# A change to a kernel

A Trainium2 kernel in Tile for eight cores. Each change is traced through the code before it is run; then its result is given, and at the end why.

## The inputs

From the reference program:

~~~python
D_MODEL = 1024
BATCH = 1
SEQ = 512
DEPTH = 1
CHUNK = 64
ATT_HEADS = 8
ATT_KV_HEADS = 2
HEAD_DIM = 64
WINDOW = 128
WIN_CHUNKS = WINDOW // CHUNK
ATT_WIDTH = ATT_HEADS * HEAD_DIM
KV_WIDTH = ATT_KV_HEADS * HEAD_DIM
SSD_INNER = D_MODEL
SSD_HEAD_DIM = 64
SSD_HEADS = SSD_INNER // SSD_HEAD_DIM
SSD_GROUPS = 2
SSD_STATE = 64
CONV_WIDTH = 4
SSD_CONV_DIM = SSD_INNER + 2 * SSD_GROUPS * SSD_STATE
DT_MIN = 0.001
DT_MAX = 0.1
N_EXPERT_GROUPS = 4
EXPERTS_PER_GROUP = 8
N_EXPERTS = N_EXPERT_GROUPS * EXPERTS_PER_GROUP
TOP_K_INNER = 2
D_FF_EXPERT = 256
PLE_DIM = 256
LN_EPS = 1e-5
RMS_EPS = 1e-5
DN_ALPHA = (2 * DEPTH) ** 0.25
DN_BETA = (8 * DEPTH) ** -0.25
NEG_INF = -1e30
IN_PROJ_DIM = ATT_WIDTH + 2 * KV_WIDTH + SSD_INNER + SSD_CONV_DIM + SSD_HEADS + 2 * D_MODEL
kernel_name = 'hybrid_swa_ssd_hmoe_deepnorm'
~~~

The reference program's inputs, by name, type and shape, before any split over the cores:

~~~text
x: bfloat16 [1, 512, 1024]
p: bfloat16 [1, 1, 512, 256]
ln0_w: bfloat16 [1024]
ln0_b: bfloat16 [1024]
w_in: bfloat16 [1, 1024, 5136]
b_gate: bfloat16 [1, 2, 1024]
conv_w: bfloat16 [1, 4, 1280]
conv_b: bfloat16 [1, 1280]
dt_bias: bfloat16 [1, 16]
a_log: bfloat16 [1, 16]
d_skip: bfloat16 [1, 16]
ssd_norm_w: bfloat16 [1, 1024]
sinks: bfloat16 [1, 8]
w_out_attn: bfloat16 [1, 512, 1024]
w_out_ssd: bfloat16 [1, 1024, 1024]
w_out: bfloat16 [1, 1024, 1024]
ln1_w: bfloat16 [1, 1024]
ln1_b: bfloat16 [1, 1024]
w_router_group: bfloat16 [1, 1024, 4]
b_router_group: bfloat16 [1, 4]
w_router_expert: bfloat16 [1, 1024, 32]
b_router_expert: bfloat16 [1, 32]
w_exp_gate: bfloat16 [1, 4, 8, 1024, 256]
w_exp_up: bfloat16 [1, 4, 8, 1024, 256]
w_exp_down: bfloat16 [1, 4, 8, 256, 1024]
w_ple: bfloat16 [1, 256, 1024]
w_ple_gate: bfloat16 [1, 1024, 1024]
b_ple_gate: bfloat16 [1, 1024]
ln2_w: bfloat16 [1, 1024]
ln2_b: bfloat16 [1, 1024]
~~~

## The kernel

This version passes the check below.

~~~python
import numpy as np
import ml_dtypes
from concourse import mybir
import concourse.bass as bass
BF = mybir.dt.bfloat16
F32 = mybir.dt.float32
AF = mybir.ActivationFunctionType
OP = mybir.AluOpType
AX = mybir.AxisListType
C8 = ("core_a", "core_b", "hbm")
GROUPS = [list(range(8))]
ALPHA = 2.0 ** 0.25
NEG = -1e30
CAP = 64
CAP2 = 32
PIECES = {(0, 1): 2, (0, 3): 2, (1, 1): 2, (1, 2): 1, (1, 3): 1}
def input_shard_spec():
    exp = (None, ("core_a", "core_b"), "hbm", None, None)
    return {
        "p": (None, None, C8, None),
        "b_gate": (None, None, C8),
        "dt_bias": (None, C8),
        "a_log": (None, C8),
        "d_skip": (None, C8),
        "sinks": (None, C8),
        "w_exp_gate": exp,
        "w_exp_up": exp,
        "w_exp_down": exp,
    }
def _consts():
    i = np.arange(128)
    ident = np.eye(128, dtype=np.float32)
    ustrict = (i[:, None] < i[None, :]).astype(np.float32)
    uincl = (i[:, None] <= i[None, :]).astype(np.float32)
    ones = np.ones((128, 384), np.float32)
    iota = np.broadcast_to(np.arange(CAP, dtype=np.float32), (128, CAP))
    maskneg = np.where(i[None, :] >= i[:, None], 0.0, NEG).astype(np.float32)
    sel = np.zeros((128, 4, 64), np.float32)
    for p in range(128):
        for b in range(4):
            sel[p, b, 4 * (p % 16) + b] = 1.0
    cb = np.concatenate([ident, uincl, ones, maskneg, ustrict, iota, sel.reshape(128, 256)], axis=1).astype(ml_dtypes.bfloat16)
    cf = np.concatenate([ident, np.roll(ident, 64, axis=1)], axis=1).astype(np.float32)
    q = np.arange(128)[:, None]
    j = np.arange(256)[None, :]
    dist = np.abs(128 + q - j).astype(np.float32)
    rel = j // 64 - q // 64
    valid = (rel == 1) | (rel == 2)
    ab = np.stack([np.where(valid, -(2.0 ** -(h + 1)) * dist, NEG) for h in range(8)]).astype(np.float32)
    par = np.stack([np.broadcast_to(np.array([1.0 - h % 2, h % 2], np.float32), (128, 2)) for h in range(8)])
    ab = np.concatenate([ab, par], axis=2).astype(np.float32)
    return cb, cf, ab
def kernel(tc, ins, outs):
    E = mybir.EngineType
    with tc.manual_schedule(engines={E.Activation, E.PE, E.DVE, E.SP}):
        _body(tc, ins, outs)
def _body(tc, ins, outs):
    nc = tc.nc
    pid = nc.partition_id()
    grp = nc.snap(pid // 4) if hasattr(nc, "snap") else pid // 4
    cb_np, cf_np, ab_np = _consts()
    cb_d = nc.inline_tensor(cb_np, name="c_bf")
    cf_d = nc.inline_tensor(cf_np, name="c_f32")
    ab_d = nc.inline_tensor(ab_np, name="c_ab")
    wpool_cm = tc.tile_pool(name="w", bufs=1)
    p1_cm = tc.tile_pool(name="ps1", bufs=1, space=bass.MemoryType.PSUM)
    pp_cm = tc.tile_pool(name="ps", bufs=7, space=bass.MemoryType.PSUM)
    with wpool_cm as W, pp_cm as PP, p1_cm as P1:
        def ps(name, shape=(128, 512), dt=F32):
            return PP.tile(list(shape), dt, tag="ps", name=name)
        def ps1(name, shape=(128, 512), dt=F32):
            return P1.tile(list(shape), dt, tag="ps1", name=name)
        share = {"rowx": "xx", "s3x": "wo", "r3x": "ws", "xsl": "pe", "sgx": "thx", "ax": "thb", "r2": "hT", "s3": "wp", "r3": "wa", "r4": "ws", "wed": "xx", "PTx": "pTs", "axT": "dg", "h2": "wg", "Pm": "MM", "PT": "LL", "xg": "sc",
                 "ysl": "rowm", "gs": "pe", "h1f": "pTs", "sg": "ho", "h1p": "dg", "sq": "qT", "yn": "kT",
                 "att": "xsT", "yw": "xdt", "s4": "sz", "pre": "thx", "s2": "thb", "h1b": "thz", "act": "Bt", "h1": "Gb", "ga": "rowm", "ex": "d1x",
                 "pu": "Ct", "h1c": "rsB", "gsc": "xp", "sgm": "zs"}
        def sb(name, shape, dt=BF):
            return W.tile(list(shape), dt, name=name, tag="t_" + share.get(name, name))
        xx = sb("xx", [128, 2, 4, 1024])
        x, xn = xx[:, 0], xx[:, 1]
        xv = ins["x"][0].rearrange("(b p) d -> p b d", p=128)
        cb = sb("cb", [128, cb_np.shape[1]])
        cf = sb("cf", [128, cf_np.shape[1]], F32)
        va = sb("va", [16, 128])
        vr = sb("vr", [34, 128])
        cbr = sb("cbr", [1, 256])
        srow = sb("srow", [1, 8])
        sd, ad, gd = nc.sync.dma_start, nc.scalar.dma_start, nc.gpsimd.dma_start
        rowv = lambda ap, k: ap.rearrange("(k p) -> k p", k=k)
        cw = ins["conv_w"][0]
        cbv = ins["conv_b"][0]
        ad(out=x[:, 0, :], in_=xv[:, 0, :])
        sd(out=cb[:, 0:128], in_=cb_d[:, 0:128])
        sd(out=x[:, 1, :], in_=xv[:, 1, :])
        ad(out=x[:, 2, :], in_=xv[:, 2, :])
        sd(out=va[0:8, :], in_=rowv(ins["ln0_w"][:], 8))
        sd(out=va[8:16, :], in_=rowv(ins["ln0_b"][:], 8))
        sd(out=x[:, 3, :], in_=xv[:, 3, :])
        nc.scalar.preload_act_table_set("natural_log_exp_and_others")
        sd(out=cb[:, 128:768], in_=cb_d[:, 128:768])
        sd(out=vr[0:4, :], in_=cw[:, bass.ds(pid * 128, 128)])
        sd(out=vr[4:8, :].rearrange("j (u c) -> j u c", u=2), in_=cw[:, 1024:1280].rearrange("j (u g c) -> j u g c", u=2, g=2)[:, :, bass.ds(grp, 1), :].squeeze(2))
        sd(out=srow[:, 0:2], in_=ins["dt_bias"][:, :])
        sd(out=srow[:, 2:4], in_=ins["a_log"][:, :])
        sd(out=srow[:, 4:6], in_=ins["d_skip"][:, :])
        sd(out=srow[:, 6:7], in_=ins["sinks"][:, :])
        sd(out=vr[8:10, :], in_=ins["b_gate"][0])
        sd(out=vr[10:18, :], in_=rowv(ins["ssd_norm_w"][0], 8))
        sd(out=vr[18:26, :], in_=rowv(ins["ln1_w"][0], 8))
        sd(out=vr[26:34, :], in_=rowv(ins["ln1_b"][0], 8))
        sd(out=cbr[:, 0:128], in_=cbv[bass.ds(pid * 128, 128)].unsqueeze(0))
        sd(out=cbr[:, 128:256].rearrange("o (u c) -> o u c", u=2), in_=cbv[1024:1280].rearrange("(o u g c) -> o u g c", o=1, u=2, g=2)[:, :, bass.ds(grp, 1), :].squeeze(2))
        ident, uincl, ones_b = (cb[:, 128 * j:128 * (j + 1)] for j in range(3))
        ux = cb[:, 128:640]
        maskneg, ustr = cb[:, 640:768], cb[:, 768:896]
        iota = cb[:, 896:896 + CAP]
        sel = cb[:, 896 + CAP:896 + CAP + 256].rearrange("p (b t) -> p b t", b=4)
        identf, swapf = (cf[:, 128 * j:128 * (j + 1)] for j in range(2))
        wi = ins["w_in"][0].rearrange("(k p) c -> p k c", p=128)
        wp = sb("wp", [128, 4, 8, 128])
        wx, wbc, wqk, wz = (wp[:, j] for j in range(4))
        wvd = sb("wvd", [128, 8, 66])
        wg = sb("wg", [128, 2, 8, 128])
        gd(out=wqk[:, :, 0:64], in_=wi[:, :, bass.ds(pid * 64, 64)])
        gd(out=wqk[:, :, 64:128], in_=wi[:, :, bass.ds(grp * 64 + 512, 64)])
        gd(out=wvd[:, :, 64:66], in_=wi[:, :, bass.ds(pid * 2 + 3072, 2)])
        gd(out=wvd[:, :, 0:64], in_=wi[:, :, bass.ds(grp * 64 + 640, 64)])
        gd(out=wx, in_=wi[:, :, bass.ds(pid * 128 + 1792, 128)])
        for u in range(2):
            gd(out=wbc[:, :, 64 * u:64 * u + 64], in_=wi[:, :, bass.ds(grp * 64 + 2816 + 128 * u, 64)])
        ab = sb("ab", [128, 258], F32)
        sd(out=ab[:], in_=ab_d[bass.ds(pid, 1)].squeeze(0))
        sd(out=cf[:], in_=cf_d[:, :])
        sd(out=cb[:, 768:], in_=cb_d[:, 768:])
        flight = []
        def big(out, in_, depth=3, after=None):
            i = nc.sync.dma_start(out=out, in_=in_)
            for j in ([flight[-depth]] if len(flight) >= depth else []) + ([after] if after is not None else []):
                tc.add_manual_dep(i.ins, j.ins.name, mybir.DependencyInfo(mybir.DependencyClass.Sync, mybir.DependencyReason.DATA), reason="bounded prefetch")
            flight.append(i)
        big(wz, wi[:, :, bass.ds(pid * 128 + 768, 128)])
        for j in range(2):
            big(wg[:, j], wi[:, :, bass.ds(pid * 128 + 3088 + 1024 * j, 128)])
        wa = sb("wa", [128, 4, 1024])
        big(wa[:], ins["w_out_attn"][0].rearrange("(r p) c -> p r c", p=128))
        ws = sb("ws", [128, 8, 1024])
        wsv = ins["w_out_ssd"][0].rearrange("(r p) c -> p r c", p=128)
        for j in range(4):
            big(ws[:, 2 * j:2 * j + 2], wsv[:, 2 * j:2 * j + 2])
        wo = sb("wo", [128, 8, 1024])
        wov = ins["w_out"][0].rearrange("(r p) c -> p r c", p=128)
        for j in range(4):
            big(wo[:, 2 * j:2 * j + 2], wov[:, 2 * j:2 * j + 2])
        xo = sb("xo", [128, 512])
        for c in range(2):
            cs = slice(512 * c, 512 * c + 512)
            hs = slice(64 * c, 64 * c + 64)
            gd(out=xo[hs, :], in_=ins["x"][0][bass.ds(pid * 64, 64), cs])
        wrb = sb("wrb", [128, 8, 36])
        gd(out=wrb[:, :, 0:4], in_=ins["w_router_group"][0].rearrange("(k p) c -> p k c", p=128))
        gd(out=wrb[:, :, 4:36], in_=ins["w_router_expert"][0].rearrange("(k p) c -> p k c", p=128))
        rb = sb("rb", [1, 36])
        gd(out=rb[:, 0:4], in_=ins["b_router_group"][:, :])
        gd(out=rb[:, 4:36], in_=ins["b_router_expert"][:, :])
        brow = sb("brow", [1, 1024])
        gd(out=brow[:], in_=ins["b_ple_gate"][0:1, :])
        po = sb("po", [64, 256])
        gd(out=po[:], in_=ins["p"][0, 0])
        names = ("ln0_w", "ln0_b", "ln1_w", "ln1_b", "ln2_w", "ln2_b")
        rows = {nm: sb("row_" + nm, [128, 512]) for nm in names[2:]}
        rowx = sb("rowx", [1, 4, 1024])
        rowz = sb("rowz", [1, 2, 1024])
        def load_rows():
            for j, nm in enumerate(names):
                gd(out=rowx[:, j, :] if j < 4 else rowz[:, j - 4, :], in_=ins[nm][:].unsqueeze(0) if j < 2 else ins[nm][0:1, :])
        cn = sb("cn", [128, 8], F32)
        nc.vector.memset(cn[:, 0:1], 1e-5)
        nc.vector.memset(cn[:, 1:2], -0.5)
        one5 = sb("one5", [128, 512])
        nc.vector.memset(one5[:], 1.0)
        xp = sb("xp", [128, 2, 516])
        nc.vector.memset(xp[:, :, 0:3], 0.0)
        def warm(name, n, pool=ps1):
            pw_ = pool("warm" + name)
            for _ in range(n):
                nc.tensor.matmul(pw_[:], one5[:, 0:128], one5[:], start=True, stop=True)
        def spread(j, pool, n=0):
            pr_ = pool("prow_%d" % j)
            for _ in range(n):
                nc.tensor.matmul(pr_[:], one5[:, 0:128], one5[:], start=True, stop=True)
            for c in range(2):
                nc.tensor.matmul(pr_[64 * c:64 * c + 64, :], ones_b[0:1, 0:64], (rowx[:, j] if j < 4 else rowz[:, j - 4])[:, 512 * c:512 * c + 512], start=True, stop=True, skip_group_check=True)
            return pr_
        def rstd_act(var_ap, out_ap, scale=1.0):
            nc.scalar.activation(out_ap, var_ap, AF.Ln, scale=scale, bias=cn[0:out_ap.shape[0], 0:1])
            nc.scalar.activation(out_ap, out_ap, AF.Exp, scale=-0.5)
        st0 = sb("st0", [128, 4, 2, 6], F32)
        mv0 = sb("mv0", [128, 4, 2], F32)
        rs0 = sb("rs0", [128, 4], F32)
        sa0 = sb("sa0", [128, 2], F32)
        hT = sb("hT", [128, 8, 512])
        vf = sb("vf", [128, 56], F32)
        def stats0(b):
            for c in range(2):
                nc.vector.bn_stats(st0[:, b, c, :], x[:, b, 512 * c:512 * c + 512])
            nc.vector.bn_aggr(mv0[:, b, :], st0[:, b].rearrange("p a c -> p (a c)"))
        warm("0", 13)
        pT = [ps("pT%d" % u, [128, 2, 512], BF) for u in range(4)]
        pva = ps1("pva", [128, 50], BF)
        def norm0(b):
            nc.vector.tensor_scalar(xn[:, b, :], x[:, b, :], mv0[:, b, 0:1], rs0[:, b:b + 1], OP.subtract, OP.mult)
        def trans0(b):
            for k in range(8):
                nc.tensor.transpose(pT[k // 2][:, k % 2, 128 * b:128 * b + 128], xn[:, b, 128 * k:128 * k + 128], ident)
        stats0(0)
        rstd_act(mv0[:, 0, 1:2], rs0[:, 0:1])
        nc.scalar.activation(xn[:, 2, :], x[:, 2, :], AF.Identity, accum_out=sa0[:, 0:1])
        stats0(1)
        norm0(0)
        rstd_act(mv0[:, 1, 1:2], rs0[:, 1:2])
        nc.scalar.activation(xn[:, 2, :], x[:, 2, :], AF.Square, accum_out=sa0[:, 1:2])
        nc.tensor.transpose(pva[:, 0:16], va[:], ident[0:16, 0:16])
        trans0(0)
        warm("a", 7, ps)
        stats0(3)
        nc.vector.tensor_copy(vf[:, 0:16], pva[:, 0:16])
        rstd_act(mv0[:, 3, 1:2], rs0[:, 3:4])
        nc.vector.tensor_scalar(mv0[:, 2, :], sa0[:], 1.0 / 1024, None, OP.mult)
        nc.vector.scalar_tensor_tensor(sa0[:, 0:1], mv0[:, 2, 0:1], mv0[:, 2, 0:1], mv0[:, 2, 1:2], OP.mult, OP.subtract)
        nc.vector.tensor_scalar(mv0[:, 2, 1:2], sa0[:, 0:1], -1.0, 0.0, OP.mult, OP.max)
        rstd_act(mv0[:, 2, 1:2], rs0[:, 2:3])
        norm0(1)
        trans0(1)
        norm0(3)
        trans0(3)
        norm0(2)
        trans0(2)
        warm("1", 9, ps)
        for k in range(8):
            src = pT[k // 2][:, k % 2, :]
            if k in (0, 1, 6):
                nc.scalar.activation(hT[:, k, :], src, AF.Identity, scale=vf[:, k:k + 1], bias=vf[:, 8 + k:9 + k])
            else:
                nc.vector.tensor_scalar(hT[:, k, :], src, vf[:, k:k + 1], vf[:, 8 + k:9 + k], OP.mult, OP.add)
        load_rows()
        nc.tensor.transpose(pva[:, 16:50], vr[:], ident[0:34, 0:34])
        nc.vector.tensor_copy(vf[:, 16:50], pva[:, 16:50])
        vfb = sb("vfb", [128, 16])
        nc.vector.tensor_copy(vfb[:], pva[:, 34:50])
        dg = sb("dg", [128, 2, 4, 128])
        for c in range(2):
            for j in range(4):
                nc.gpsimd.tensor_scalar(dg[:, c, j, :], ident, vf[:, 16 + 4 * c + j:17 + 4 * c + j], None, OP.mult)
        psr = ps1("psr", [128, 7])
        nc.tensor.matmul(psr[:], ones_b[0:1, :], srow[:, 0:7], start=True, stop=True)
        sv = sb("sv", [128, 8], F32)
        nc.vector.tensor_copy(sv[:, 0:2], psr[:, 0:2])
        nc.scalar.activation(sv[:, 2:4], psr[:, 2:4], AF.Exp)
        for h in range(2):
            nc.vector.tensor_scalar(sv[64 * h:64 * h + 64, 4:5], psr[64 * h:64 * h + 64, 4 + h:5 + h], 0.25, None, OP.mult)
        nc.vector.tensor_copy(sv[:, 6:7], psr[:, 6:7])
        def proj(name, w):
            pt = ps(name)
            for k in range(8):
                nc.tensor.matmul(pt[:], w[:, k, :], hT[:, k, :], start=(k == 0), stop=(k == 7))
            return pt
        pvd = ps("pvd", [128, 4, 66])
        for b in range(4):
            for k in range(8):
                nc.tensor.matmul(pvd[:, b, :], hT[:, k, 128 * b:128 * b + 128], wvd[:, k, :], start=(k == 0), stop=(k == 7))
        pqk = proj("pqk", wqk)
        d1 = sb("d1", [128, 4, 2], F32)
        d2 = sb("d2", [128, 4, 2], F32)
        d3 = sb("d3", [128, 4, 2], F32)
        dtt = sb("dtt", [128, 4, 2], F32)
        dts = sb("dts", [128, 4, 2], F32)
        dA = sb("dA", [128, 4, 2], F32)
        dAb = sb("dAb", [128, 2, 4, 2])
        nc.vector.tensor_tensor(d1[:], pvd[:, :, 64:66], sv[:, 0:2].unsqueeze(1).to_broadcast([128, 4, 2]), OP.add)
        nc.scalar.activation(d2[:], d1[:], AF.Abs)
        nc.scalar.activation(d3[:], d2[:], AF.Exp, scale=-1.0)
        nc.scalar.activation(d2[:], d3[:], AF.Ln, bias=1.0)
        nc.scalar.preload_act_table_set("exp_and_others")
        v = sb("v", [128, 4, 2, 64])
        for u in range(2):
            nc.vector.tensor_scalar(v[:, :, u, :], pvd[:, :, 0:64], ab[:, 256 + u:257 + u], None, OP.mult)
        nc.vector.scalar_tensor_tensor(dtt[:], d1[:], 0.0, d2[:], OP.max, OP.add)
        nc.vector.scalar_tensor_tensor(dA[:], dtt[:], -1.0, sv[:, 2:4].unsqueeze(1).to_broadcast([128, 4, 2]), OP.mult, OP.mult)
        nc.vector.tensor_copy(dAb[:, 0], dA[:])
        nc.vector.tensor_tensor(dAb[:, 1], dA[:], dAb[:, 0], OP.subtract)
        qT = sb("qT", [64, 512])
        kT = sb("kT", [64, 512])
        nc.scalar.activation(qT[:], pqk[0:64, :], AF.Copy)
        nc.vector.tensor_copy(kT[:], pqk[64:128, :])
        px = proj("px", wx)
        nc.scalar.activation(xp[:, 0, 3:515], px[:], AF.Copy)
        pac = ps1("pac", [128, 4, 2])
        for i in range(2):
            nc.tensor.matmul(pac[:], uincl, dAb[:, i], start=(i == 0), stop=False, skip_group_check=True)
        for c in range(3):
            for i in range(2):
                nc.tensor.matmul(pac[:, c + 1:4, :], ones_b, dAb[:, i, c:c + 1, :].to_broadcast([128, 3 - c, 2]), start=False, stop=(c == 2 and i == 1), skip_group_check=True)
        nac = sb("nac", [128, 4, 2], F32)
        nc.vector.tensor_scalar(nac[:], pac[:], -1.0, None, OP.mult)
        prow = [ps("prow0"), ps("prow1")]
        rowm = sb("rowm", [128, 2, 4, 128], F32)
        LL = sb("LL", [128, 2, 1280])
        offs = [0, 512, 896, 1152]
        def prow_mm(h):
            for c in range(4):
                for i in range(2):
                    nc.tensor.matmul(prow[h][:, 128 * c:512], dAb[:, i, c, h:h + 1].to_broadcast([128, 128]), ux[:, 0:512 - 128 * c], start=(c == 0 and i == 0), stop=(c == 3 and i == 1), skip_group_check=True)
        def rowmask(h):
            nc.vector.tensor_tensor(rowm[:, h], prow[h][:].rearrange("p (b l) -> p b l", b=4), maskneg.unsqueeze(1).to_broadcast([128, 4, 128]), OP.add)
        def decay(h):
            for q in range(4):
                if q < 3:
                    nc.scalar.activation(LL[:, h, offs[q] + 128:offs[q] + 512 - 128 * q], prow[h][:, 128 * (q + 1):512], AF.Exp, bias=nac[:, q, h:h + 1])
                nc.scalar.activation(LL[:, h, offs[q]:offs[q] + 128], rowm[:, h, q, :], AF.Exp, bias=nac[:, q, h:h + 1])
        pair_n = []
        def pair_begin(src):
            st = sb("stp%d" % len(pair_n), [128, 12], F32)
            pair_n.append(1)
            nc.vector.bn_stats(st[:, 0:6], src)
            return st
        def pair_end(st, mv, pool=ps1):
            psw = pool("psw%d" % len(pair_n), [128, 6])
            pair_n.append(1)
            nc.tensor.matmul(psw[:], swapf, st[:, 0:6], start=True, stop=True)
            nc.vector.tensor_copy(st[:, 6:12], psw[:])
            nc.vector.bn_aggr(mv, st[:])
        def pair_stats(src, mv):
            pair_end(pair_begin(src), mv)
        mvo = sb("mvo", [128, 2], F32)
        rso = sb("rso", [128, 1], F32)
        ho = sb("ho", [128, 512], F32)
        prow_mm(0)
        rowmask(0)
        decay(0)
        sc = sb("sc", [128, 4, 256], F32)
        nc.gpsimd.memset(sc[:, 0, 0:128], NEG)
        psc = [ps("psc0", [128, 2, 256]), ps("psc1", [128, 2, 256])]
        for i in range(4):
            k0 = max(0, 128 * (i - 1))
            c0 = 128 if i == 0 else 0
            nc.tensor.matmul(psc[i // 2][:, i % 2, c0:256], qT[:, 128 * i:128 * i + 128], kT[:, k0:128 * (i + 1)], start=True, stop=True)
        prow_mm(1)
        pbc = proj("pbc", wbc)
        nc.vector.scalar_tensor_tensor(sc[:, 0, 128:256], psc[0][:, 0, 128:256], 0.125, ab[:, 128:256], OP.mult, OP.add)
        nc.vector.scalar_tensor_tensor(sc[:, 1, :], psc[0][:, 1, :], 0.125, ab[:, 0:256], OP.mult, OP.add)
        nc.vector.scalar_tensor_tensor(sc[:, 2:4, :], psc[1][:], 0.125, ab[:, 0:256].unsqueeze(1).to_broadcast([128, 2, 256]), OP.mult, OP.add)
        rowmask(1)
        nc.vector.tensor_copy(xp[:, 1, 3:515], pbc[:])
        mx = sb("mx", [128, 4], F32)
        nmx = sb("nmx", [128, 4], F32)
        es = sb("es", [128, 4], F32)
        sm = sb("sm", [128, 4], F32)
        nc.vector.tensor_reduce(mx[:], sc[:], AX.X, OP.max)
        nc.vector.tensor_scalar(nmx[:], mx[:], sv[:, 6:7], -1.0, OP.max, OP.mult)
        hbg = sb("hbg", [128, 2], F32)
        nc.vector.tensor_scalar(hbg[:], vf[:, 24:26], 0.5, None, OP.mult)
        nc.vector.tensor_scalar(dts[:], dtt[:], 0.0625, None, OP.mult)
        ddg = sb("ddg", [128, 128])
        nc.vector.tensor_scalar(ddg[:], ident, sv[:, 4:5], None, OP.mult)
        def conv(name, c):
            pt = ps(name)
            for j in range(4):
                nc.tensor.matmul(pt[:], dg[:, c, j, :], xp[:, c, j:j + 512], start=(j == 0), stop=False)
            nc.tensor.matmul(pt[:], cbr[:, 128 * c:128 * c + 128], one5[0:1, :], start=False, stop=True)
            return pt
        pcx = conv("pcx", 0)
        pcb = conv("pcb", 1)
        decay(1)
        xsT = sb("xsT", [128, 512])
        thx = sb("thx", [128, 512])
        Bt = sb("Bt", [64, 512])
        Ct = sb("Ct", [64, 512])
        thb = sb("thb", [128, 512])
        pe = sb("pe", [128, 4, 256])
        def pexp(i):
            nc.scalar.activation(pe[:, i, :], sc[:, i, :], AF.Exp, bias=nmx[:, i:i + 1], accum_out=sm[:, i:i + 1])
        nc.scalar.activation(thx[:], pcx[:], AF.Tanh, scale=0.5)
        nc.scalar.activation(es[:], nmx[:], AF.Exp, bias=sv[:, 6:7])
        pexp(0)
        nc.scalar.activation(thb[:], pcb[:], AF.Tanh, scale=0.5)
        for i in range(1, 4):
            pexp(i)
        nc.vector.scalar_tensor_tensor(xsT[:], thx[:], 1.0, pcx[:], OP.add, OP.mult)
        st_o = pair_begin(xo[:])
        pxs = ps("pxs", [128, 4, 128], BF)
        for b in range(4):
            nc.tensor.transpose(pxs[:, b, :], xsT[:, 128 * b:128 * b + 128], ident)
        def half(pt, w, ks):
            for k in ks:
                nc.tensor.matmul(pt[:], w[:, k, :], hT[:, k, :], start=(k == 0), stop=(k == 7))
        pgt0 = ps("pgt0")
        half(pgt0, wg[:, 0], range(4))
        nc.vector.scalar_tensor_tensor(Bt[:], thb[0:64, :], 1.0, pcb[0:64, :], OP.add, OP.mult)
        nc.vector.scalar_tensor_tensor(Ct[:], thb[64:128, :], 1.0, pcb[64:128, :], OP.add, OP.mult)
        pg = [ps("pg0"), ps("pg1"), ps("pg2", [128, 256])]
        gap = [pg[0][:], pg[1][:, 0:384], pg[2][:], pg[1][:, 384:512]]
        for q in range(4):
            nc.tensor.matmul(gap[q], Bt[:, 128 * q:128 * q + 128], Ct[:, 128 * q:512], start=True, stop=True)
        half(pgt0, wg[:, 0], range(4, 8))
        pz = ps("pz")
        half(pz, wz, range(5))
        xdt = sb("xdt", [128, 4, 2, 64])
        nc.vector.tensor_tensor(xdt[:], pxs[:].rearrange("p b (h e) -> p b h e", h=2), dts[:].unsqueeze(3).to_broadcast([128, 4, 2, 64]), OP.mult)
        nc.vector.tensor_tensor(sm[:], sm[:], es[:], OP.add)
        nc.vector.reciprocal(es[:], sm[:])
        MM = sb("MM", [128, 2, 1280])
        Gb = sb("Gb", [128, 1280])
        for q in range(4):
            n = 512 - 128 * q
            nc.scalar.activation(Gb[:, offs[q]:offs[q] + n], gap[q], AF.Copy)
            nc.vector.tensor_tensor(MM[:, :, offs[q]:offs[q] + n], Gb[:, offs[q]:offs[q] + n].unsqueeze(1).to_broadcast([128, 2, n]), LL[:, :, offs[q]:offs[q] + n], OP.mult)
        for i in range(4):
            nc.vector.tensor_scalar(pe[:, i, :], pe[:, i, :], es[:, i:i + 1], None, OP.mult)
        pT2 = ps("pT2", [128, 8, 128], BF)
        for i in range(4):
            if i > 0:
                nc.tensor.transpose(pT2[:, 2 * i, :], pe[:, i, 0:128], ident)
            nc.tensor.transpose(pT2[:, 2 * i + 1, :], pe[:, i, 128:256], ident)
        half(pz, wz, range(5, 8))
        sz = sb("sz", [128, 512])
        thz = sb("thz", [128, 512])
        s1g = [sb("s1g%d" % j, [128, 8, 64]) for j in range(2)]
        s1t = sb("s1t", [128, 8, 64])
        s1y = sb("s1y", [128, 8, 64])
        r1g = [sb("r1g%d" % j, [128, 8, 64]) for j in range(2)]
        r1t = sb("r1t", [128, 8, 64])
        r1y = sb("r1y", [128, 8, 64])
        st8 = lambda ap: ap.rearrange("p (s t) -> p s t", s=8)
        nc.scalar.activation(s1g[0][:], st8(pgt0[:]), AF.Tanh, scale=0.5, bias=hbg[:, 0:1])
        nc.scalar.activation(thz[:], pz[:], AF.Tanh, scale=0.5)
        pTs = sb("pTs", [128, 8, 128])
        nc.scalar.activation(pTs[:, 1:8, :], pT2[:, 1:8, :], AF.Copy)
        nc.vector.scalar_tensor_tensor(sz[:], thz[:], 1.0, pz[:], OP.add, OP.mult)
        py = ps("py")
        nc.tensor.matmul(py[:], ddg[:], xsT[:], start=True, stop=False, skip_group_check=True)
        for q in range(4):
            n = 512 - 128 * q
            for h in range(2):
                nc.tensor.matmul(py[64 * h:64 * h + 64, 128 * q:512], xdt[:, q, h, :], MM[:, h, offs[q]:offs[q] + n], start=False, stop=(q == 3), skip_group_check=True)
        nc.scalar.preload_act_table_set("natural_log_exp_and_others")
        s1y_ready = nc.vector.tensor_tensor(s1y[:], st8(py[:]), st8(sz[:]), OP.mult)
        pair_end(st_o, mvo[:])
        def row(j, nm):
            pr = spread(j, ps)
            nc.scalar.activation(rows[nm][:], pr[:], AF.Copy)
        pgt1 = ps("pgt1")
        half(pgt1, wg[:, 1], range(2))
        pat = ps("pat")
        for i in range(4):
            if i > 0:
                nc.tensor.matmul(pat[:, 128 * i:128 * i + 128], v[:, i - 1].rearrange("p u d -> p (u d)"), pTs[:, 2 * i, :], start=True, stop=False)
            nc.tensor.matmul(pat[:, 128 * i:128 * i + 128], v[:, i].rearrange("p u d -> p (u d)"), pTs[:, 2 * i + 1, :], start=(i == 0), stop=True)
        half(pgt1, wg[:, 1], range(2, 8))
        s1t_ready = nc.vector.tensor_copy(s1t[:], st8(pat[:]))
        nc.gpsimd.tensor_scalar(rso[:], mvo[:, 1:2], 1e-5, None, OP.add)
        nc.gpsimd.tensor_tensor(rso[:], rso[:], cn[:, 1:2], OP.pow)
        with tc.collective(replica_groups=GROUPS, shared_outs=[r1g[0][:], r1g[1][:], r1t[:], r1y[:]], sems=4) as cc:
            A2A = dict(rearrange="R p S f -> S p R f")
            tiles = ((r1y, s1y), (r1g[0], s1g[0]), (r1t, s1t), (r1g[1], s1g[1]))
            e1 = [cc.remote_dma_broadcast_einops(tiles[n][0][:], tiles[n][1][:], remote_sem=cc.sems[n], **A2A) for n in range(3)]
            for n in range(3):
                cc.wait_inc(cc.sems[n], e1[n], acquire=[tiles[n][0][:]])
            sq = sb("sq", [128, 8, 64])
            nc.scalar.activation(sq[:], r1y[:], AF.Square)
            yw = sb("yw", [128, 8, 64])
            nc.vector.tensor_tensor(yw[:], r1y[:], vf[:, 26:34].unsqueeze(2).to_broadcast([128, 8, 64]), OP.mult)
            prs = ps("prs", [128, 2, 64])
            for g in range(2):
                for r in range(4):
                    nc.tensor.matmul(prs[:, g, :], ones_b, sq[:, 4 * g + r, :], start=(r == 0), stop=(r == 3))
            row01 = [spread(j, ps) for j in range(2)]
            rsn = sb("rsn", [128, 2, 64], F32)
            rstd_act(prs[:], rsn[:], scale=1.0 / 512)
            nc.scalar.preload_act_table_set("exp_and_others")
            s1g_ready = nc.scalar.activation(s1g[1][:], st8(pgt1[:]), AF.Tanh, scale=0.5, bias=hbg[:, 1:2])
            nc.scalar.preload_act_table_set("natural_log_exp_and_others")
            e1.append(cc.remote_dma_broadcast_einops(tiles[3][0][:], tiles[3][1][:], remote_sem=cc.sems[3], **A2A))
            cc.wait_inc(cc.sems[3], e1[3], acquire=[tiles[3][0][:]])
        att = sb("att", [128, 4, 64])
        rpair = r1t[:].rearrange("p (r u) f -> p r u f", u=2)
        nc.vector.tensor_tensor(att[:], rpair[:, :, 0], rpair[:, :, 1], OP.add)
        yn = sb("yn", [128, 2, 4, 64])
        nc.vector.tensor_tensor(yn[:], yw[:].rearrange("p (g r) t -> p g r t", g=2), rsn[:].unsqueeze(2).to_broadcast([128, 2, 4, 64]), OP.mult)
        wrl = sb("wrl", [128, 8, 36], F32)
        nc.vector.tensor_tensor(wrl[:], wrb[:], vf[:, 34:42].unsqueeze(2).to_broadcast([128, 8, 36]), OP.mult)
        pya = ps("pya", [128, 8, 64])
        for j in range(8):
            for r in range(4):
                nc.tensor.matmul(pya[:, j, :], wa[:, r, 128 * j:128 * j + 128], att[:, r, :], start=(r == 0), stop=(r == 3))
        wpl = sb("wpl", [128, 2, 1024])
        big(wpl[:], ins["w_ple"][0].rearrange("(k p) c -> p k c", p=128), 2)
        wpg = sb("wpg", [128, 8, 1024])
        wpv = ins["w_ple_gate"][0].rearrange("(k p) c -> p k c", p=128)
        weg = sb("weg", [128, 4, 8, 256])
        weu = sb("weu", [128, 4, 8, 256])
        wed = sb("wed", [128, 4, 2, 1024])
        def load_gate(e, after=None):
            big(weg[:, e], ins["w_exp_gate"][0, 0, e].rearrange("(k p) f -> p k f", p=128), 2, after)
        def load_up(e, after=None):
            big(weu[:, e], ins["w_exp_up"][0, 0, e].rearrange("(k p) f -> p k f", p=128), 2, after)
        def load_ple(j):
            big(wpg[:, 2 * j:2 * j + 2], wpv[:, 2 * j:2 * j + 2], 2)
        load_gate(0)
        load_up(0, s1t_ready)
        load_gate(1)
        load_up(1, s1g_ready)
        load_ple(0)
        load_ple(1)
        load_gate(2)
        load_up(2)
        pys = [ps("pys%d" % u, [128, 4, 64]) for u in range(2)]
        for j in range(8):
            for r in range(8):
                nc.tensor.matmul(pys[j // 4][:, j % 4, :], ws[:, r, 128 * j:128 * j + 128], yn[:, r // 4, r % 4, :], start=(r == 0), stop=(r == 7))
        ga = sb("ga", [128, 512], F32)
        gs = sb("gs", [128, 512], F32)
        pre = sb("pre", [128, 8, 64])
        v3 = lambda t: t[:].rearrange("p (r t) -> p r t", r=8)
        nc.vector.scalar_tensor_tensor(v3(ga), r1g[0][:], 1.0, pya[:], OP.add, OP.mult)
        nc.vector.scalar_tensor_tensor(ho[:], xo[:], mvo[:, 0:1], row01[0][:], OP.subtract, OP.mult)
        nc.vector.scalar_tensor_tensor(ho[:], ho[:], rso[:], row01[1][:], OP.mult, OP.add)
        nc.gpsimd.tensor_scalar(ho[:], ho[:], ALPHA, None, OP.mult)
        for u in range(2):
            us = slice(4 * u, 4 * u + 4)
            nc.vector.scalar_tensor_tensor(v3(gs)[:, us], r1g[1][:, us], 1.0, pys[u][:], OP.add, OP.mult)
            nc.vector.tensor_tensor(pre[:, us], v3(ga)[:, us], v3(gs)[:, us], OP.add)
        h1p = sb("h1p", [128, 512], F32)
        h1c = sb("h1c", [128, 512], F32)
        h1 = sb("h1", [128, 512], F32)
        mv1 = sb("mv1", [128, 2], F32)
        nmu = sb("nmu", [128, 1], F32)
        rs1 = sb("rs1", [128, 1], F32)
        row(2, "ln1_w")
        row(3, "ln1_b")
        pm = ps("pm")
        for r in range(8):
            for c in range(2):
                nc.tensor.matmul(pm[64 * c:64 * c + 64, :], pre[:, r, :], wo[:, r, 512 * c:512 * c + 512], start=(r == 0), stop=(r == 7), skip_group_check=True)
        pob = sb("pob", [128, 2, 64])
        ppo = ps("ppo", [128, 2, 64], BF)
        for k in range(2):
            nc.tensor.transpose(ppo[:, k, :], po[:, 128 * k:128 * k + 128], ident[0:64, 0:64])
        pws = ps("pws", [64, 2, 36])
        for j in range(2):
            for k in range(8):
                nc.tensor.matmul(pws[:, j, :], vfb[:, 8 * j + k:8 * j + k + 1].to_broadcast([128, 64]), wrb[:, k, :], start=(k == 0), stop=(j == 0 and k == 7))
        nc.tensor.matmul(pws[:, 1, :], ones_b[0:1, 0:64], rb[:], start=False, stop=True)
        wsum = sb("wsum", [64, 2, 36], F32)
        nc.vector.scalar_tensor_tensor(h1p[:], pm[:], 0.5, ho[:], OP.mult, OP.add)
        ph = ps("ph", [128, 4, 128])
        for k in range(4):
            nc.tensor.transpose(ph[:, k, :], h1p[:, 128 * k:128 * k + 128], identf)
        h1f = sb("h1f", [128, 4, 128], F32)
        nc.scalar.activation(h1f[:], ph[:], AF.Copy)
        st_h = pair_begin(h1p[:])
        nc.vector.tensor_copy(pob[:], ppo[:])
        nc.vector.tensor_copy(wsum[:], pws[:])
        pair_end(st_h, mv1[:])
        rstd_act(mv1[:, 1:2], rs1[:])
        nc.vector.tensor_scalar(nmu[:], mv1[:, 0:1], -1.0, None, OP.mult)
        plg = ps("plg", [64, 36])
        for k in range(8):
            nc.tensor.matmul(plg[:], h1f[:, k % 4, 64 * (k // 4):64 * (k // 4) + 64], wrl[:, k, :], start=(k == 0), stop=(k == 7))
        nc.vector.scalar_tensor_tensor(h1c[:], h1p[:], mv1[:, 0:1], rows["ln1_w"][:], OP.subtract, OP.mult)
        s2 = sb("s2", [128, 512])
        r2 = sb("r2", [128, 4, 1024])
        r2m = sb("r2m", [128, 4, 32])
        r2w = sb("r2w", [128, 4, 32])
        s2m = sb("s2m", [64, 32])
        s2w = sb("s2w", [64, 32])
        with tc.collective(replica_groups=GROUPS, shared_outs=[r2[:], r2m[:], r2w[:]], sems=4) as cc:
            AGP = dict(repeat="R (a b) f -> S (R a) b f", sizes={"b": 4})
            def send_h(c):
                return cc.remote_dma_broadcast_einops(r2[:, :, 512 * c:512 * c + 512], s2[64 * c:64 * c + 64, :], remote_sem=cc.sems[c], **AGP)
            lg = sb("lg", [64, 36], F32)
            nc.vector.scalar_tensor_tensor(lg[:], wsum[:, 0, :], nmu[0:64, :], plg[:], OP.mult, OP.add)
            nc.vector.scalar_tensor_tensor(lg[:], lg[:], rs1[0:64, :], wsum[:, 1, :], OP.mult, OP.add)
            t1 = sb("t1", [64, 16], F32)
            nc.vector.tensor_reduce(t1[:, 0:1], lg[:, 0:4], AX.X, OP.max)
            gm = sb("gm", [64, 4], F32)
            nc.vector.tensor_scalar(gm[:], lg[:, 0:4], t1[:, 0:1], NEG, OP.is_lt, OP.mult)
            el = sb("el", [64, 4, 8], F32)
            nc.vector.tensor_tensor(el[:], lg[:, 4:36].rearrange("p (g e) -> p g e", g=4), gm[:].unsqueeze(2).to_broadcast([64, 4, 8]), OP.add)
            elf = el[:].rearrange("p g e -> p (g e)")
            m8 = sb("m8", [64, 8], F32)
            nc.vector.max(m8[:], elf)
            nc.vector.tensor_scalar(s2m[:], elf, m8[:, 1:2], None, OP.is_ge)
            im = cc.remote_dma_broadcast_einops(r2m[:], s2m[:], remote_sem=cc.sems[2], **AGP)
            s2_ready = nc.vector.scalar_tensor_tensor(s2[:], h1c[:], rs1[:], rows["ln1_b"][:], OP.mult, OP.add)
            i0 = send_h(0)
            i1 = send_h(1)
            cc.wait_inc(cc.sems[2], im, acquire=[r2m[:]])
            load_gate(3, s2_ready)
            load_up(3)
            for e in range(4):
                big(wed[:, e], ins["w_exp_down"][0, 0, e].rearrange("(k p) d -> p k d", p=128), 2, s2_ready)
            for j in (2, 3):
                load_ple(j)
            ppl = ps("ppl")
            for k in range(2):
                for c in range(2):
                    nc.tensor.matmul(ppl[64 * c:64 * c + 64, :], pob[:, k, :], wpl[:, k, 512 * c:512 * c + 512], start=(k == 0), stop=(k == 1), skip_group_check=True)
            warm("2", 4)
            h1b = sb("h1b", [128, 4, 128])
            phb = ps("phb", [128, 4, 128], BF)
            for k in range(4):
                nc.tensor.transpose(phb[:, k, :], s2[:, 128 * k:128 * k + 128], ident)
            nc.scalar.activation(h1b[:], phb[:], AF.Copy)
            nc.vector.tensor_scalar(t1[:, 1:2], t1[:, 0:1], -1.0, None, OP.mult)
            nc.vector.tensor_scalar(t1[:, 3:4], m8[:, 0:1], -1.0, None, OP.mult)
            eg = sb("eg", [64, 4], F32)
            ex = sb("ex", [64, 32], F32)
            nc.scalar.activation(eg[:], lg[:, 0:4], AF.Exp, bias=t1[:, 1:2], accum_out=t1[:, 2:3])
            nc.scalar.activation(ex[:], elf, AF.Exp, bias=t1[:, 3:4])
            nc.scalar.activation(t1[:, 4:5], m8[:, 1:2], AF.Exp, bias=t1[:, 3:4])
            nc.scalar.preload_act_table_set("exp_and_others")
            h2 = sb("h2", [128, 512], F32)
            sg = sb("sg", [128, 512], F32)
            pgl = ps1("pgl")
            def ple(k):
                for c in range(2):
                    nc.tensor.matmul(pgl[64 * c:64 * c + 64, :], h1b[:, k % 4, 64 * (k // 4):64 * (k // 4) + 64], wpg[:, k, 512 * c:512 * c + 512], start=False, stop=(k == 7), skip_group_check=True)
            mk = sb("mk", [128, 4, 4])
            nc.vector.tensor_copy(mk[:], r2m[:, :, bass.ds(pid * 4, 4)])
            ppos = ps("ppos", [128, 4, 4])
            nc.tensor.matmul(ppos[:], ustr, mk[:], start=True, stop=False, skip_group_check=True)
            for c in range(3):
                nc.tensor.matmul(ppos[:, c + 1:4, :], ones_b, mk[:, c:c + 1, :].to_broadcast([128, 3 - c, 4]), start=False, stop=(c == 2), skip_group_check=True)
            pct = ps("pct", [128, 32])
            for b in range(4):
                nc.tensor.matmul(pct[:], ones_b, r2m[:, b, :], start=(b == 0), stop=(b == 3))
            for c in range(2):
                nc.tensor.matmul(pgl[64 * c:64 * c + 64, :], ones_b[0:1, 0:64], brow[:, 512 * c:512 * c + 512], start=True, stop=False, skip_group_check=True)
            for k in range(4):
                ple(k)
            far = sb("far", [128, 4, 4], F32)
            nc.vector.tensor_scalar(far[:], mk[:], -1.0, -8192.0, OP.add, OP.mult)
            pos = sb("pos", [128, 4, 4], F32)
            posb = sb("posb", [128, 4, 4])
            nc.vector.tensor_tensor(posb[:], ppos[:], far[:], OP.add)
            cmh = sb("cmh", [128, 4, 4])
            Pm = sb("Pm", [128, 4, 4, CAP])
            def slots(cap):
                Pv = Pm[:].rearrange("p b e c -> p (b e c)")[:, 0:16 * cap].rearrange("p (b e c) -> p b e c", b=4, e=4)
                for b in range(4):
                    nc.vector.tensor_tensor(Pv[:, b], iota[:, 0:cap].unsqueeze(1).to_broadcast([128, 4, cap]), posb[:, b, :].unsqueeze(2).to_broadcast([128, 4, cap]), OP.is_equal)
            slots(CAP)
            nc.vector.tensor_tensor(pos[:], ppos[:], far[:], OP.add)
            nc.vector.tensor_scalar(t1[:, 5:6], t1[:, 4:5], 1.0, t1[:, 2:3], OP.add, OP.mult)
            nc.vector.reciprocal(t1[:, 6:7], t1[:, 5:6])
            nc.vector.scalar_tensor_tensor(s2w[:], ex[:], t1[:, 6:7], s2m[:], OP.mult, OP.mult)
            iw = cc.remote_dma_broadcast_einops(r2w[:], s2w[:], remote_sem=cc.sems[3], **AGP)
            cc.wait_inc(cc.sems[0], i0, acquire=[r2[:, :, 0:512]])
            cc.wait_inc(cc.sems[1], i1, acquire=[r2[:, :, 512:1024]])
            cc.wait_inc(cc.sems[3], iw, acquire=[r2w[:]])
        cmax = sb("cmax", [128, 1], F32)
        cint = sb("cint", [128, 1], mybir.dt.int32)
        nc.vector.tensor_reduce(cmax[:], pct[:], AX.X, OP.max)
        nc.vector.tensor_copy(cint[:], cmax[:])
        pu = sb("pu", [128, 512])
        nc.vector.tensor_scalar(pu[:], ppl[:], 0.5, None, OP.mult)
        nc.vector.scalar_tensor_tensor(h1[:], h1c[:], rs1[:], rows["ln1_b"][:], OP.mult, OP.add)
        xg = sb("xg", [128, 8, 4 * CAP])
        act = sb("act", [128, 4, 2, CAP])
        PT = sb("PT", [128, 2, 4, 128])
        wsl = sb("wsl", [128, 2], F32)
        ysl = sb("ysl", [128, 2, 1024])
        s3 = sb("s3", [128, 2, 4, 512])
        r3 = sb("r3", [128, 2, 4, 512])
        sgm = sb("sgm", [128, 2, CAP], F32)
        cnts = []
        def moe_pass(cap, send):
            n, per = 4 * cap // 128, 128 // cap
            flat = lambda t, k: t[:].rearrange(k)
            Pf = flat(Pm, "p b e c -> p (b e c)")[:, 0:16 * cap].rearrange("p (b s) -> p b s", b=4)
            xv = flat(xg, "p k s -> p (k s)")[:, 0:32 * cap].rearrange("p (k s) -> p k s", k=8)
            av = flat(act, "p e f c -> p (e f c)")[:, 0:8 * cap].rearrange("p (e f c) -> p e f c", e=4, f=2)
            for k in range(0, 8, 2):
                pt = ps("pgx%d" % k, [128, 2, 4 * cap])
                for kk in range(2):
                    for b in range(4):
                        nc.tensor.matmul(pt[:, kk, :], r2[:, b, 128 * (k + kk):128 * (k + kk) + 128], Pf[:, b], start=(b == 0), stop=(b == 3))
                if k % 4 == 0:
                    nc.scalar.activation(xv[:, k:k + 2, :], pt[:], AF.Copy)
                else:
                    nc.vector.tensor_copy(xv[:, k:k + 2, :], pt[:])
            pPT = ps("pPT", [128, 4 * n, 128], BF)
            for i in range(n):
                for b in range(4):
                    nc.tensor.transpose(pPT[:, 4 * i + b, :], Pf[:, b, 128 * i:128 * i + 128], ident)
            nc.vector.tensor_copy(cmh[:], r2w[:, :, bass.ds(pid * 4, 4)])
            nc.vector.tensor_copy(PT[:, 0:n].rearrange("p i b t -> p (i b) t"), pPT[:])
            for e in range(4):
                pgu = [ps("pgg%d" % e, [128, 2, cap]), ps("pgu%d" % e, [128, 2, cap])]
                for t, w in ((0, weg), (1, weu)):
                    for f in range(2):
                        for k in range(8):
                            nc.tensor.matmul(pgu[t][:, f, :], w[:, e, k, 128 * f:128 * f + 128], xv[:, k, cap * e:cap * e + cap], start=(k == 0), stop=(k == 7))
                nc.scalar.activation(sgm[:, :, 0:cap], pgu[0][:], AF.Tanh, scale=0.5)
                nc.vector.scalar_tensor_tensor(sgm[:, :, 0:cap], sgm[:, :, 0:cap], 1.0, pgu[0][:], OP.add, OP.mult)
                nc.vector.tensor_tensor(av[:, e], sgm[:, :, 0:cap], pgu[1][:], OP.mult)
                if e == 0:
                    pw = ps("pw", [128, n, 4])
                    for i in range(n):
                        for b in range(4):
                            nc.tensor.matmul(pw[:, i, :], Pf[:, b, 128 * i:128 * i + 128], cmh[:, b, :], start=(b == 0), stop=(b == 3))
                if e == 1:
                    for i in range(n):
                        for j in range(per):
                            js = slice(cap * j, cap * j + cap)
                            nc.vector.tensor_scalar(wsl[js, i:i + 1], pw[js, i, per * i + j:per * i + j + 1], 0.5, None, OP.mult)
            cnts.append(nc.values_load(cint[0:1, 0:1], min_val=0, max_val=512))
            with tc.If(cnts[0] > CAP):
                nc.vector.memset(s3x[:], 0.0)
                nc.vector.tensor_scalar(pos[:], pos[:], -float(CAP - CAP2), None, OP.add)
                with tc.For_i(0, (cnts[0] - CAP + (CAP2 - 1)) // CAP2, 1):
                    nc.vector.tensor_scalar(pos[:], pos[:], -float(CAP2), None, OP.add)
                    nc.vector.tensor_copy(posb[:], pos[:])
                    overflow_pass()
                send_x()
            for i in range(n):
                for c in range(2):
                    pd = ps("pd%d%d" % (i, c))
                    for f in range(2):
                        for j in range(per):
                            e = per * i + j
                            nc.tensor.matmul(pd[cap * j:cap * j + cap, :], av[:, e, f, :], wed[:, e, f, 512 * c:512 * c + 512], start=(f == 0), stop=(f == 1), skip_group_check=True)
                    if c == 0:
                        nc.scalar.activation(ysl[:, i, 512 * c:512 * c + 512], pd[:], AF.Copy, scale=wsl[:, i:i + 1])
                    else:
                        nc.vector.tensor_scalar(ysl[:, i, 512 * c:512 * c + 512], pd[:], wsl[:, i:i + 1], None, OP.mult)
            for c in range(2):
                if c == 1:
                    for k in range(4, 8):
                        ple(k)
                for b in range(4):
                    po_ = ps("po%d%d" % (b, c))
                    for i in range(n):
                        nc.tensor.matmul(po_[:], PT[:, i, b, :], ysl[:, i, 512 * c:512 * c + 512], start=(i == 0), stop=(i == n - 1))
                    dst = s3[:, c, b, :]
                    if (b + c) % 2 == 0:
                        nc.scalar.activation(dst, po_[:], AF.Copy)
                    else:
                        nc.vector.tensor_copy(dst, po_[:])
                    if (c, b) in PIECES:
                        send(c, b)
                    if (c, b) == (1, 1):
                        nc.scalar.activation(sg[:], pgl[:], AF.Tanh, scale=0.5)
                    if (c, b) == (1, 3):
                        nc.vector.scalar_tensor_tensor(sg[:], sg[:], 1.0, pu[:], OP.add, OP.mult)
                        nc.vector.scalar_tensor_tensor(h2[:], h1[:], ALPHA, sg[:], OP.mult, OP.add)
        s3x = sb("s3x", [128, 2, 4, 512])
        r3x = sb("r3x", [128, 2, 4, 512])
        PTx = sb("PTx", [128, 4, 128])
        axT = sb("axT", [128, 2, 128])
        wsx = sb("wsx", [128, 1], F32)
        xs_ = sb("xsl", [128, 2, 512])
        sgx = sb("sgx", [128, 256], F32)
        ax = sb("ax", [128, 256])
        def overflow_pass():
            n = 4 * CAP2
            Px = Pm[:].rearrange("p b e c -> p (b e c)")[:, 0:4 * n].rearrange("p (b s) -> p b s", b=4)
            xf = xg[:].rearrange("p k s -> p (k s)")[:, 0:8 * n].rearrange("p (k s) -> p k s", k=8)
            yx = ysl[:].rearrange("p i d -> p (i d)")[:, 0:1024].rearrange("p (c d) -> p c d", c=2)
            slots(CAP2)
            for c in range(2):
                pt = ps("pox%d" % c)
                for b in range(4):
                    nc.tensor.matmul(pt[:], Px[:, b], r2[:, b, 512 * c:512 * c + 512], start=(b == 0), stop=(b == 3))
                if c == 0:
                    nc.scalar.activation(xs_[:, c, :], pt[:], AF.Copy)
                else:
                    nc.vector.tensor_copy(xs_[:, c, :], pt[:])
            pw = ps("pwx", [128, 4])
            for b in range(4):
                nc.tensor.matmul(pw[:], Px[:, b], cmh[:, b, :], start=(b == 0), stop=(b == 3))
            for e in range(4):
                es_ = slice(CAP2 * e, CAP2 * e + CAP2)
                nc.vector.tensor_scalar(wsx[es_, :], pw[es_, e:e + 1], 0.5, None, OP.mult)
            pxt = ps("pxt", [128, 8, n], BF)
            for k in range(8):
                nc.tensor.transpose(pxt[:, k, :], xs_[:, k // 4, 128 * (k % 4):128 * (k % 4) + 128], ident)
            nc.scalar.activation(xf[:, 0:4, :], pxt[:, 0:4, :], AF.Copy)
            nc.vector.tensor_copy(xf[:, 4:8, :], pxt[:, 4:8, :])
            pPx = ps("pPx", [128, 4, 128], BF)
            for b in range(4):
                nc.tensor.transpose(pPx[:, b, :], Px[:, b], ident)
            nc.vector.tensor_copy(PTx[:], pPx[:])
            pgx = [ps("pggx", [128, 256]), ps("pgux", [128, 256])]
            for t, w in ((0, weg), (1, weu)):
                for k in range(8):
                    for e in range(4):
                        nc.tensor.matmul(pgx[t][CAP2 * e:CAP2 * e + CAP2, :], xf[:, k, CAP2 * e:CAP2 * e + CAP2], w[:, e, k, :], start=(k == 0), stop=(k == 7), skip_group_check=True, tile_position=(0, CAP2 * e))
            th = sgx[:]
            nc.scalar.activation(th, pgx[0][:], AF.Tanh, scale=0.5)
            nc.vector.scalar_tensor_tensor(th, th, 1.0, pgx[0][:], OP.add, OP.mult)
            nc.vector.scalar_tensor_tensor(ax[:], th, wsx[:], pgx[1][:], OP.mult, OP.mult)
            pax = ps("pax", [128, 2, 128], BF)
            for f in range(2):
                nc.tensor.transpose(pax[:, f, :], ax[:, 128 * f:128 * f + 128], ident)
            af = axT[:]
            nc.vector.tensor_copy(af, pax[:])
            for c in range(2):
                pd = ps("pdx%d" % c)
                for f in range(2):
                    for e in range(4):
                        nc.tensor.matmul(pd[CAP2 * e:CAP2 * e + CAP2, :], af[:, f, CAP2 * e:CAP2 * e + CAP2], wed[:, e, f, 512 * c:512 * c + 512], start=(f == 0), stop=(f == 1), skip_group_check=True, tile_position=(0, CAP2 * e))
                if c == 0:
                    nc.scalar.activation(yx[:, c, :], pd[:], AF.Copy)
                else:
                    nc.vector.tensor_copy(yx[:, c, :], pd[:])
            for c in range(2):
                for b in range(4):
                    po_ = ps("pox%d%d" % (b, c))
                    nc.tensor.matmul(po_[:], PTx[:, b, :], yx[:, c, :], start=True, stop=(b % 2 == 0))
                    dst = s3x[:, c, b, :]
                    if b % 2 == 0:
                        nc.vector.tensor_tensor(dst, dst, po_[:], OP.add)
                    else:
                        nc.tensor.matmul(po_[:], ident, dst, start=False, stop=True)
                        nc.scalar.activation(dst, po_[:], AF.Copy)
        RS = dict(rearrange="R (S a) b f -> S (R a) b f", sizes={"a": 16})
        def collect(name, r):
            pf = ps(name)
            for c in range(2):
                for b in range(4):
                    nc.tensor.matmul(pf[64 * c:64 * c + 64, :], sel[:, b, :], r[:, c, b, :], start=(b == 0), stop=(b == 3), skip_group_check=True)
            nc.vector.tensor_tensor(h2[:], h2[:], pf[:], OP.add)
        with tc.collective(replica_groups=GROUPS, shared_outs=[r3[:], r3x[:]], sems=6) as cc:
            incs = []
            def send(c, b):
                bs = slice(b + 1 - PIECES[c, b], b + 1)
                incs.append((c, bs, cc.remote_dma_broadcast_einops(r3[:, c, bs], s3[:, c, bs], remote_sem=cc.sems[len(incs)], **RS)))
            def send_x():
                inc = cc.remote_dma_broadcast_einops(r3x[:].rearrange("p c b f -> p (c b) f"), s3x[:].rearrange("p c b f -> p (c b) f"), remote_sem=cc.sems[5], **RS)
                cc.wait_inc(cc.sems[5], inc, acquire=[r3x[:]])
            moe_pass(CAP, send)
            for n, (c, bs, inc) in enumerate(incs):
                cc.wait_inc(cc.sems[n], inc, acquire=[r3[:, c, bs]])
        row_ps = [spread(4, ps), spread(5, ps)]
        for j in range(2):
            nc.scalar.activation(rows[names[4 + j]][:], row_ps[j][:], AF.Copy)
        nc.scalar.preload_act_table_set("natural_log_exp_and_others")
        with tc.If(cnts[0] > CAP):
            collect("pfx", r3x)
        warm("4", 5)
        collect("pf", r3)
        mv2 = sb("mv2", [128, 2], F32)
        rs2 = sb("rs2", [128, 1], F32)
        pair_stats(h2[:], mv2[:])
        rstd_act(mv2[:, 1:2], rs2[:])
        s4 = sb("s4", [128, 512])
        nc.vector.scalar_tensor_tensor(h2[:], h2[:], mv2[:, 0:1], rows["ln2_w"][:], OP.subtract, OP.mult)
        nc.vector.scalar_tensor_tensor(s4[:], h2[:], rs2[:], rows["ln2_b"][:], OP.mult, OP.add)
        r4 = sb("r4", [128, 4, 1024])
        with tc.collective(replica_groups=GROUPS, shared_outs=[r4[:]], sems=2) as cc:
            incs = [cc.remote_dma_broadcast_einops(r4[:, :, 512 * c:512 * c + 512], s4[64 * c:64 * c + 64, :], remote_sem=cc.sems[c], repeat="R (a b) f -> S (R a) b f", sizes={"b": 4}) for c in range(2)]
            for c in range(2):
                cc.wait_inc(cc.sems[c], incs[c], acquire=[r4[:, :, 512 * c:512 * c + 512]])
        ov = outs[0][0].rearrange("(p b) f -> p b f", b=4)
        for c in range(2):
            nc.sync.dma_start(out=ov[:, :, 512 * c:512 * c + 512], in_=r4[:, :, 512 * c:512 * c + 512])
~~~

## The check

Each version is built for the chip and then run in the instruction-level simulator with its race detector on. The run must end, and the outputs must be finite and agree with the reference within bounds. A version can fail by a data race, a semaphore race, a deadlock, NaN or inf, wrong values, a read of memory that it has not written, or a refusal by the build. The simulator fills memory that was never written with NaN and refuses most reads of bytes that still belong to an earlier tile. Tile gives a tile its slot at its first write; tiles of one tag take their slots in the order in which the code first writes them, while other ready work may be reordered; a deadlock over slots is found when the kernel is built.

## Change 1, to the kernel above

~~~diff
--- before.py
+++ after.py
@@ -714,6 +714,7 @@
                         for j in range(per):
                             js = slice(cap * j, cap * j + cap)
                             nc.vector.tensor_scalar(wsl[js, i:i + 1], pw[js, i, per * i + j:per * i + j + 1], 0.5, None, OP.mult)
+            warm("x", 2)
             cnts.append(nc.values_load(cint[0:1, 0:1], min_val=0, max_val=512))
             with tc.If(cnts[0] > CAP):
                 nc.vector.memset(s3x[:], 0.0)
~~~

### Trace

1. The diff has one hunk. It adds `warm("x", 2)` in `moe_pass`, after the `for e in range(4)` loop and before `cnts.append(nc.values_load(...))`. It creates a PSUM tile named `pwarmx` and two PE matmuls that write it. It touches no semaphore by name, no SBUF output and no index of other code.

2. Which pool does it take? The helper is `def warm(name, n, pool=ps1)`, and the new call passes no pool, so the tile comes from `ps1`: `P1.tile(list(shape), dt, tag="ps1", name=name)`. That pool is `tc.tile_pool(name="ps1", bufs=1, space=bass.MemoryType.PSUM)`. There is one slot, one 2 KiB bank. The other pool has 7 slots, so all 8 banks of PSUM are taken and no spare bank exists.

3. Are the operands legal? `one5[:, 0:128]` is the stationary operand, [128, 128] bf16. `one5[:]` is the moving operand, 512 columns. The output is [128, 512] fp32, 2048 bytes, exactly one bank. `one5` was set by `nc.vector.memset(one5[:], 1.0)` early on, and it has its own tag, since no entry of `share` maps to it. Both matmuls have `start=True, stop=True`. Nothing here is refused or unwritten.

4. Who holds the single `ps1` slot at this point? The users of the tag before `moe_pass` run in order: `pwarm0`, `pva`, `psr`, `pac`, the `psw` tiles of `pair_end`, `pwarm2`, then `pgl = ps1("pgl")`. The first write of `pgl` is the bias matmul, `ones_b[0:1, 0:64], brow[...]`, with `start=True, stop=False`, ahead of `moe_pass`. It is followed by `for k in range(4): ple(k)`. So `pgl` has owned the slot since the second collective.

5. Is `pgl` finished when the new line comes? Its later accesses are in `moe_pass`, below the new line. With c = 1, `for k in range(4, 8): ple(k)` issues 8 more matmuls into `pgl` with `start=False`. At (c, b) = (1, 1), `nc.scalar.activation(sg[:], pgl[:], AF.Tanh, scale=0.5)` reads it. That activation is its last access, so the tile cannot be released before it.

6. Could the added matmuls slide behind those accesses? The kernel body runs under `tc.manual_schedule(engines={E.Activation, E.PE, E.DVE, E.SP})`, so PE keeps the written order. The first `pwarmx` matmul stands before the `pd` matmuls, before `ple(4)` to `ple(7)` and before the `po_` matmuls. The `tc.If(cnts[0] > CAP)` block between them is scheduled as a unit and offers no way round either.

7. The wait chain with real entries is as follows. The first matmul of `pwarmx` needs slot 0 of `ps1`. Slot 0 is freed after the Tanh read of `pgl` at (1, 1). That read needs `ple(7)` on PE. `ple(4)` to `ple(7)` are queued on PE behind the `pwarmx` matmul. The cycle is closed on one engine. The slot is a build-time resource, so no core count or routing count changes it.

8. Might the slot instead be shared silently, so that `pwarmx` overwrites the half-built `pgl`? A slot is handed over at the first write only after the release of the earlier tile, and the release depends on all its accessors, the later ones included. That excludes wrong sums, and leaves the wait.

9. Do other `warm` calls with the same default escape this? `warm("2", 4)` comes after the `psw` tile of `pair_end(st_h, mv1[:])`, whose only reader is the copy into `st[:, 6:12]`, already issued. It also comes before the first write of `pgl`. `warm("4", 5)` comes after `moe_pass`, hence after the Tanh read. Each finds an owner whose accesses all precede it. The new call is the only one between the two halves of `pgl`.

10. The remaining places need only a short look. `values_load` reads `cint`, written from `cmax` before `moe_pass`, and is unchanged. `cnts`, `PIECES` and the sends are unchanged. Tags in the 7-slot pool see no new tile.

11. Weighing: the operands are legal and no data order changes, but the new tile asks for the sole `ps1` slot while `pgl` still has PE work queued behind the request. This cycle is certain on every schedule that keeps PE order, and it should be met when slots are assigned at build. The forecast is a deadlock over slots.

Verdict before the run: it deadlocks (chance of passing: 3 in 100).

### Result

The version deadlocked.

~~~text
concourse.bass_interp.DeadlockException: Deadlock detected!
Tile warmx_1231 (needed by I-1232, InstMatmult from kernel.py::186) is waiting for a slot of tag 'ps1' of pool 'ps1' (bufs=1); all of that tag's slots are held by pgl_952.
If the tiles on a line above must be live at the same time, raise bufs= for their tag or give some of them another tag.
Core 0, ins I-1233, InstMatmult from kernel.py::186 deadlocked waiting for instruction I-1232, InstMatmult from kernel.py::186 to start in instruction I-1233
Core 0, ins I-1237, InstTensorLoad from kernel.py::718 deadlocked waiting for instruction I-1233, InstMatmult from kernel.py::186 to start in instruction I-1237
Core 0, ins I-1248, BassTileConditionalBlock from kernel.py::719 deadlocked waiting for instruction I-1237, InstTensorLoad from kernel.py::718 to start in instruction I-1248
Core 0, ins I-1451, InstMatmult from kernel.py::733 deadlocked waiting for instruction I-1248, BassTileConditionalBlock from kernel.py::719 to start in instruction I-1451
Core 0, ins I-1451, InstMatmult from kernel.py::733 deadlocked waiting for instruction I-1445, InstMatmult from kernel.py::821 to start in instruction I-1451
Core 0, ins I-1452, InstMatmult from kernel.py::733 deadlocked waiting for instruction I-1445, InstMatmult from kernel.py::821 to start in instruction I-1452
Core 0, ins I-1452, InstMatmult from kernel.py::733 deadlocked waiting for instruction I-1451, InstMatmult from kernel.py::733 to start in instruction I-1452
Core 0, ins I-1453, InstMatmult from kernel.py::733 deadlocked waiting for instruction I-1452, InstMatmult from kernel.py::733 to start in instruction I-1453
Core 0, ins I-1453, InstMatmult from kernel.py::733 deadlocked waiting for instruction I-1451, I
~~~

## Trying a fix

Step 7 found it: `warmx_1231`, needed by I-1232, waits for tag 'ps1' (bufs=1), held by `pgl_952`. I-1233, I-1237 and the conditional block I-1248 queue behind it. The repair must give the warm matmuls a slot that does not depend on later `pgl` work.

~~~diff
--- before.py
+++ after.py
@@ -715,5 +715,5 @@
                             js = slice(cap * j, cap * j + cap)
                             nc.vector.tensor_scalar(wsl[js, i:i + 1], pw[js, i, per * i + j:per * i + j + 1], 0.5, None, OP.mult)
-            warm("x", 2)
+            warm("x", 2, ps)
             cnts.append(nc.values_load(cint[0:1, 0:1], min_val=0, max_val=512))
             with tc.If(cnts[0] > CAP):
~~~

Both matmuls stay in place but draw from the 7-slot `ps` pool, as `warm("a", 7, ps)` does. The earlier `ps` tiles, the `pgg`, `pgu` and `pw` ones included, have all their readers written above the call, so a slot frees without later work. The new tile has no reader and ends with its second matmul. PSUM does not grow. The remaining risk is the shifted slot rotation around the `If` block, which should only change waits. Chance of passing: 96 in 100.

The patched version passed the check.

The run confirms that both warm matmuls fit at their place with a slot of `ps`; it passed the check, though the patched version was not run on a chip. The patch cures the fault and gives up nothing of the change: count, place and operands stay. It shows only that the shifted use of the 7 slots is accepted, not which slot `warmx` takes. The code shows no other place to mend.

## Why change 1 failed

The rule is that a tile gets its slot at its first write and keeps it until all its accessors are done, those written further down included. The first half comes from the stated check. The second is how Tile releases a tile, and the reported wait fits it.

Before the change nothing asked for the single `ps1` slot between the `brow` matmuls and the Tanh read, so `pgl` could stay half built across the expert work.

On a chip. The build stops while the instructions are being ordered, so no program exists and nothing reaches a chip.

The trace in hindsight. The forecast was right, and its cause is the one reported. Steps 4 to 7 decided it: the holder, its later accesses, the fixed PE order and the closed cycle.

The numbers recount: 7 + 1 banks, 512 × 4 = 2048 bytes, and 4 × 2 = 8 later `ple` matmuls. The claim that the new call is the only one between the two halves of `pgl` holds. One detail is false: step 1 names the tile `pwarmx`, and later steps repeat this form, also as `pwarm0` and `pwarm2`. The helper calls `pool("warm" + name)`, so the tiles are `warmx`, `warm0` and `warm2`. The argument does not rest on the name.

Step 9 passes over `warm("0", 13)`, which also uses the default; it comes first and finds the slot free. The patched version changes only the pool of the new tile and passes, which bears out that the operands were sound, as step 3 had it.

To carry over. When a change adds a call that allocates a tile, look up its pool (the helper's default included), its tag and `bufs`, and find the tiles that hold that tag's slots. If they hold all `bufs` slots and each of them has an access that stands behind the new first write on the same fixed-order engine, or depends on work that does, the new first write can never get a slot. With `bufs=1` one such tile is enough.
